# A change to a kernel

A Trainium2 kernel in Tile for eight cores. Each change is traced through the code before it is run; then its result is given, and at the end why.

## The inputs

From the reference program:

~~~python
D_MODEL = 1024
BATCH = 1
SEQ = 2048
DEPTH = 1
GRID_W = 64
CTX_LEN = 256
HEAD_DIM = 64
D_MIX = D_MODEL
A_WIDTH = D_MIX // 4
B_WIDTH = 3 * D_MIX // 8
C_WIDTH = D_MIX - A_WIDTH - B_WIDTH
A_BLOCKS = A_WIDTH // HEAD_DIM
B_HEADS = B_WIDTH // HEAD_DIM
C_HEADS = C_WIDTH // HEAD_DIM
CONV_W = 4
CONV_PAD_LEFT = 2
LRU_C = 8.0
GLA_RANK = 16
GLA_TAU = 16.0
CHUNK = 64
D_FF = 4 * D_MODEL
POS_BASE = 10000.0
EPS = 1e-6
SPLIT_SIZES = [A_WIDTH] * 2 + [B_WIDTH] * 4 + [GLA_RANK] + [C_WIDTH] * 4 + [C_HEADS] * 4
D_IN = sum(SPLIT_SIZES)
kernel_name = "hybrid_rglru_gla_mlstm_dit"
_drawn_inputs = setup_float32
def setup_float32(seed: int = 0) -> dict:
    key = jax.random.key(0)
    ks = jax.random.split(key, 24)
    def nrm(k, shape, s):
        return s * jax.random.normal(k, shape, jnp.float32)
    x = nrm(ks[0], (BATCH, SEQ, D_MODEL), 1.0)
    c = nrm(ks[1], (BATCH, D_MODEL), 1.0)
    ctx = nrm(ks[2], (BATCH, CTX_LEN, D_MODEL), 1.0)
    c_ctx = nrm(ks[3], (D_MODEL,), 1.0)
    ada_w = nrm(ks[4], (DEPTH, D_MODEL, 6 * D_MODEL), D_MODEL ** -0.5)
    ada_b = nrm(ks[5], (DEPTH, 6 * D_MODEL), 0.01)
    norm1_g = 1.0 + nrm(ks[6], (DEPTH, D_MODEL), 0.02)
    norm2_g = 1.0 + nrm(ks[7], (DEPTH, D_MODEL), 0.02)
    w_in = nrm(ks[8], (DEPTH, D_MODEL, D_IN), D_MODEL ** -0.5)
    conv_w = nrm(ks[9], (DEPTH, CONV_W, A_WIDTH), CONV_W ** -0.5)
    conv_b = nrm(ks[10], (DEPTH, A_WIDTH), 0.01)
    lru_gate_w = nrm(ks[11], (DEPTH, 2, 2, A_BLOCKS, HEAD_DIM, HEAD_DIM), HEAD_DIM ** -0.5)
    lru_gate_b = nrm(ks[12], (DEPTH, 2, 2, A_WIDTH), 0.01)
    p = jax.random.uniform(ks[13], (DEPTH, 2, A_WIDTH), jnp.float32, 0.9, 0.999)
    lru_lambda = jnp.log(p) - jnp.log1p(-p)
    gla_w2 = nrm(ks[14], (DEPTH, 2, GLA_RANK, B_WIDTH), GLA_RANK ** -0.5)
    gla_b2 = 2.0 + nrm(ks[15], (DEPTH, 2, B_WIDTH), 0.1)
    i_bias = nrm(ks[16], (DEPTH, 2, C_HEADS), 0.1)
    f_bias = jnp.linspace(3.0, 6.0, C_HEADS, dtype=jnp.float32) + nrm(ks[17], (DEPTH, 2, C_HEADS), 0.1)
    mlstm_gate_b = jnp.stack([i_bias, f_bias], axis=2)
    head_norm_g = 1.0 + nrm(ks[18], (DEPTH, D_MIX), 0.02)
    w_out = nrm(ks[19], (DEPTH, D_MIX, D_MODEL), D_MIX ** -0.5)
    mlp_w1 = nrm(ks[20], (DEPTH, D_MODEL, D_FF), D_MODEL ** -0.5)
    mlp_w2 = nrm(ks[21], (DEPTH, D_FF, D_MODEL), D_FF ** -0.5)
    final_g = 1.0 + nrm(ks[22], (D_MODEL,), 0.02)
    return {"x": x, "c": c, "ctx": ctx, "c_ctx": c_ctx, "ada_w": ada_w, "ada_b": ada_b,
            "norm1_g": norm1_g, "norm2_g": norm2_g, "w_in": w_in, "conv_w": conv_w, "conv_b": conv_b,
            "lru_gate_w": lru_gate_w, "lru_gate_b": lru_gate_b, "lru_lambda": lru_lambda,
            "gla_w2": gla_w2, "gla_b2": gla_b2, "mlstm_gate_b": mlstm_gate_b, "head_norm_g": head_norm_g,
            "w_out": w_out, "mlp_w1": mlp_w1, "mlp_w2": mlp_w2, "final_g": final_g}
def setup_float32(seed=0):
    import zlib
    import numpy as np
    out = dict(_drawn_inputs(seed))
    spreads = {}
    factors = {'ada_b': 2.709,
     'norm1_g': 3.212,
     'norm2_g': 11.104,
     'conv_b': 8.0,
     'lru_gate_b': 51.105,
     'head_norm_g': 22.028,
     'final_g': 8.161}
    for name, (base, spread) in spreads.items():
        noise = np.random.default_rng([zlib.crc32(name.encode()), seed]).standard_normal(out[name].shape)
        drawn = base * np.exp(spread * noise) if base else spread * noise
        out[name] = __import__('jax').numpy.asarray(drawn.astype(out[name].dtype))
    for name, factor in factors.items():
        out[name] = (out[name] * factor).astype(out[name].dtype)
    return out
def setup_inputs():
    return {k: jnp.asarray(v).astype(jnp.bfloat16) for k, v in setup_float32(0).items()}
~~~

## The kernel

This version passes the check below. Parts that the changes do not touch are left out, as marked.

~~~python
import math
import numpy as np
import ml_dtypes
import concourse.bass as bass
from concourse import mybir
from concourse.replica_groups import get_cc_xor_peer_info
BF = mybir.dt.bfloat16
F32 = mybir.dt.float32
AF = mybir.ActivationFunctionType
ALU = mybir.AluOpType
AX = mybir.AxisListType
GROUPS = [list(range(8))]
NPBF = ml_dtypes.bfloat16
NT = 294
L0 = 2
C0 = 261
LR = 290
EPS = 1e-6
def input_shard_spec():
    s = ("core_a", "core_b", "hbm")
    return {"ada_w": (None, None, s), "ada_b": (None, s)}
def _consts():
# ... lines 23 to 32 left out
    def tab(idx):
        a = (np.float32(idx) * freqs).astype(np.float32)
        return np.concatenate([np.sin(a), np.cos(a)]).astype(np.float32)
    def hl(v):
        hi = v.astype(NPBF).astype(np.float32)
        return hi, v - hi
# ... lines 39 to 93 left out
def kernel(tc, ins, outs):
    nc = tc.nc
    V, A, T, G = nc.vector, nc.scalar, nc.tensor, nc.gpsimd
    out = outs[0]
    cbn, co, cfn, fo, rtn, pcn = _consts()
    cb_d = [nc.inline_tensor(x, name="cst_bf%d" % i) for i, x in enumerate(cbn)]
# ... lines 100 to 102 left out
    pid = nc.sync.partition_id()
    def dma(o, i):
        nc.sync.dma_start(out=o, in_=i)
    def dmaa(o, i):
        nc.scalar.dma_start(out=o, in_=i)
    def tt(o, a, b, op, e=V):
        e.tensor_tensor(out=o, in0=a, in1=b, op=op)
    def ts(o, a, s1, s2, op0, op1=None, e=V):
        if op1 is None:
            e.tensor_scalar(out=o, in0=a, scalar1=s1, scalar2=None, op0=op0)
        else:
            e.tensor_scalar(out=o, in0=a, scalar1=s1, scalar2=s2, op0=op0, op1=op1)
    def stt(o, a, s, b, op0, op1):
        V.scalar_tensor_tensor(out=o, in0=a, scalar=s, in1=b, op0=op0, op1=op1)
    tanhs = []
    NOSYNC = mybir.DependencyInfo(mybir.DependencyClass.NoSync, mybir.DependencyReason.DATA)
    def act(o, i, f, bias=0.0, scale=1.0, accum=None):
        kw = {} if accum is None else dict(accum_out=accum)
        x = A.activation(o, i, f, bias=bias, scale=scale, **kw)
        if f == AF.Tanh:
            tanhs.append(x)
    def mm(o, l, r, st, sp):
        T.matmul(o, lhsT=l, rhs=r, start=st, stop=sp)
    with tc.sbuf_pool(name="w", bufs=1) as W, tc.sbuf_pool(name="s", bufs=1) as P, \
            tc.psum_pool(name="ps", bufs=4) as PS, \
            tc.psum_pool(name="pp", bufs=4) as PJ:
        def ps(shape, dt=F32):
            return PS.tile(shape, dt, name="ps", tag="ps")
        def pj(shape, dt=F32):
            return PJ.tile(shape, dt, name="pj", tag="pj")
        def table(i):
            return A.add_instruction(mybir.InstLoadActFuncSet(
                act_func_set_id=i, name=nc.get_next_instruction_name(), engine=mybir.EngineType.Activation))
        table(6)
        vecs = P.tile([32, 128], BF, name="vecs")
        vecs2 = P.tile([64, 128], BF, name="vecs2")
        V.memset(vecs[:], 0.0)
        V.memset(vecs2[:], 0.0)
        VR = {}
        vn = [0, 0]
        def vec(key, ap, n, g=1):
            VR[key] = (g, vn[g])
            dma((vecs, vecs2)[g][vn[g]:vn[g] + n, :], ap)
            vn[g] += n
        cbt = [P.tile([128, x.shape[1]], BF, name="cb%d" % i) for i, x in enumerate(cbn)]
        def C(k, rows=128):
            g, o, n = co[k]
            return cbt[g][0:rows, o:o + n]
        def wt(i, shape, nm):
            return W.tile(shape, BF, name=nm, tag="a%d" % i)
        vec("c", ins["c"][0].rearrange("(j p) -> j p", p=128), 8, 0)
        vec("cc", ins["c_ctx"].rearrange("(j p) -> j p", p=128), 8, 0)
        vec("adab", ins["ada_b"][0].rearrange("(j p) -> j p", p=128), 6, 0)
        dma(cbt[0][:], cb_d[0][:, :])
        rt = P.tile([12, 512], BF, name="rt", tag="lf")
        dma(rt[:], rt_d[bass.ds(pid, 1), :, :].squeeze(0))
        dma(cbt[1][:], cb_d[1][:, :])
        xb = wt(4, [128, 2, 1024], "xb")
        x3b = wt(5, [38, 1024], "x3b")
        dma(x3b[2:34, :], ins["ctx"][0, bass.ds(pid * 32, 32), :])
        dma(x3b[0:2, :], ins["ctx"][0, bass.ds((pid * 32 + 254) % 256, 2), :])
        dma(x3b[34:35, :], ins["ctx"][0, bass.ds((pid * 32 + 32) % 256, 1), :])
        dma(x3b[35:37, :], ins["x"][0, bass.ds((pid * 256 + 2046) % 2048, 2), :])
        dma(x3b[37:38, :], ins["x"][0, bass.ds((pid * 256 + 256) % 2048, 1), :])
        for t in range(2):
            dma(xb[:, t, :], ins["x"][0, bass.ds(pid * 256 + t * 128, 128), :])
        adaw = [wt(6, [128, 8, 384], "adaw0"), wt(7, [128, 8, 384], "adaw1")]
        ada_src = ins["ada_w"][0].rearrange("(j p) n -> p j n", p=128)
# ... lines 171 to 174 left out
        wsm = W.tile([128, 8, 40], BF, name="wsm")
        dma(wsm[:, :, 0:16], win[:, :, 2048:2064])
        dma(wsm[:, :, 16:40], win[:, :, 3600:3624])
        w2p = P.tile([32, 2, 384], BF, name="w2p", tag="w2p")
# ... lines 179 to 181 left out
        gbb = P.tile([128, 1], BF, name="gbb")
# ... lines 183 to 193 left out
        pc = P.tile([128, 40], F32, name="pc")
        cf = P.tile([128, cfn.shape[1]], F32, name="cf")
        def CF(k):
            o, n = fo[k]
            return cf[:, o:o + n]
        mine = P.tile([128, 6, 2], F32, name="mine")
        gbias = P.tile([128, 1], F32, name="gbias")
        onecol = P.tile([128, 1], F32, name="onecol")
        V.memset(onecol[:], 1.0)
        epsc = P.tile([128, 1], F32, name="epsc")
        V.memset(epsc[:], EPS)
        tiny = P.tile([128, 1], F32, name="tiny")
        V.memset(tiny[:], 1e-30)
        def rstd_of(ss, n, shape):
            r = P.tile(shape, F32, name="rstd", tag="rstd%d" % shape[1], bufs=2)
            act(r[:], ss, AF.Ln, bias=epsc[0:shape[0]], scale=1.0 / n)
            act(r[:], r[:], AF.Exp, scale=-0.5)
            return r
        vf = P.tile([128, 96], F32, name="vf")
        def vecT(g):
            vv, n = (vecs, vecs2)[g], (32, 64)[g]
            pv = ps([128, 128], BF)
            T.transpose(pv[:, 0:n], vv[:], C("ident")[0:n, 0:n])
            V.tensor_copy(vf[:, 32 * g:32 * g + n], pv[:, 0:n])
        vecT(0)
        def VF(k, n):
            g, o = VR[k]
            return vf[:, 32 * g + o:32 * g + o + n]
        cact = P.tile([128, 2, 8], BF, name="cact")
        ce = P.tile([128, 16], F32, name="ce")
# ... lines 224 to 227 left out
        hT = P.tile([128, 8, NT], BF, name="hT", tag="hT")
        x32 = P.tile([128, 2, 1024], F32, name="x32")
        pts, xfs, xns = {}, {}, {}
        for t in (2, 0, 1):
            n = 38 if t == 2 else 128
            src = x3b[:] if t == 2 else xb[:, t, :]
            if t == 2:
                x3f = P.tile([38, 1024], F32, name="x3f", tag="q1")
# ... lines 236 to 252 left out
        for t in (2, 0, 1):
            n = 38 if t == 2 else 128
            xf = xfs[t]
            ss = P.tile([128, 1], F32, name="ss", tag="ss", bufs=2)
            junk = P.tile([128, 1024], BF, name="junk", tag="junk")
            act(junk[0:n, :], xf, AF.Square, accum=ss[0:n])
            r = rstd_of(ss[0:n], 1024, [n, 1])
            xn = P.tile([128, 1024], BF, name="xn", tag="t2k", bufs=3)
# ... lines 261 to 269 left out
        mods = P.tile([128, 8, 12], F32, name="mods")
        with tc.collective(replica_groups=GROUPS, shared_outs=[mods[:]], sems=1) as cc:
            (r,) = cc.sems
            inc = cc.remote_dma_broadcast_einops(
                mods[:], mine[:].rearrange("p a b -> p (a b)"), remote_sem=r, repeat="R p f -> S p R f")
            cc.wait_inc(r, inc, acquire=[mods[:]])
        for x in (cf, cbt[2], pc):
            V.tensor_copy(x[0:1, 0:1], mine[0:1, 0, 0:1])
# ... lines 278 to 280 left out
        selp = P.tile([128, 12, 64], BF, name="selp")
        G.tensor_copy(selp[:], C("oh").unsqueeze(2).to_broadcast([128, 12, 64]))
        selpf = P.tile([128, 12, 64], F32, name="selpf", tag="Y")
# ... lines 284 to 294 left out
        wg = P.tile([128, 8, 128], BF, name="wg")
        V.memset(wg[:], 0.0)
        lgw = ins["lru_gate_w"][0].rearrange("d g (t hh) i e -> hh i (d g t) e", hh=2)
        for hh in range(2):
# ... lines 299 to 303 left out
        def mod(m, v):
            return modv[:, m * 8:(m + 1) * 8, v]
        vecT(1)
        s1 = P.tile([128, 2, 8], F32, name="s1")
        h1 = P.tile([128, 2, 8], F32, name="h1")
# ... lines 309 to 311 left out
        s2 = P.tile([128, 8], F32, name="s2")
        stt(s2[:], mod(4, 0), 1.0, VF("n2", 8), ALU.add, ALU.mult)
        for t in (2, 0, 1):
            pt = pts[t]
            if t == 2:
                def bc(x, m):
                    return x.unsqueeze(2).to_broadcast([128, 8, m])
                for (o, a, m, v) in ((259, 0, 35, 1), (0, 35, 2, 0), (258, 37, 1, 0)):
                    tmp = P.tile([128, 8, 35], F32, name="htmp", tag="htmp", bufs=1)
# ... lines 321 to 329 left out
        def bcast_mods():
            gsrc = P.tile([128, 16], BF, name="gsrc")
            for i, m in enumerate((2, 5)):
                V.tensor_copy(gsrc[:, 8 * i:8 * i + 8], mod(m, 0))
            pg = ps([16, 128], BF)
            T.transpose(pg[:], gsrc[:], C("ident"))
            grow = P.tile([16, 128], BF, name="grow")
            V.tensor_copy(grow[:], pg[:])
            res = []
            for i, tag in enumerate(("tr", "g2b")):
                gb = P.tile([128, 1024], BF, name="gb%d" % i, tag=tag)
                for hf in range(2):
                    pg = ps([128, 512])
                    for j4 in range(4):
                        j = i * 8 + hf * 4 + j4
                        mm(pg[:, j4 * 128:(j4 + 1) * 128], C("ident")[0:16, j:j + 1].to_broadcast([16, 128]), grow[:], True, True)
                    A.copy(gb[:, hf * 512:(hf + 1) * 512], pg[:])
                res.append(gb)
            return res
        sp = P.tile([128, 4], F32, name="sp")
        spt = P.tile([128, 4], F32, name="spt")
        act(spt[:], VF("lam", 4), AF.Abs)
        act(spt[:], spt[:], AF.Exp, scale=-1.0)
        act(spt[:], spt[:], AF.Ln, bias=onecol[:])
        stt(sp[:], VF("lam", 4), 0.0, spt[:], ALU.min, ALU.subtract)
        ts(sp[:], sp[:], -4.0, None, ALU.mult)
        nsp = P.tile([128, 4], F32, name="nsp")
        ts(nsp[:], sp[:], -1.0, None, ALU.mult)
        dgc = P.tile([128, 8, 128], BF, name="dgc", tag="t2k", bufs=3)
        for j in range(8):
            ts(dgc[:, j, :], C("ident"), VF("cw", 8)[:, j:j + 1], None, ALU.mult)
        V.tensor_copy(gbias[:], gbb[:])
        ts(gbias[0:32, :], CF("ident")[0:32, 22:23], gbias[0:32, :], None, ALU.add)
        wm = P.tile([128, 8, 128], BF, name="wm", tag="qi")
        V.memset(wm[:], 0.0)
        for (o, a, n) in ((6, 0, 16), (64, 16, 6), (96, 22, 6), (0, 28, 6), (32, 34, 6)):
            V.tensor_copy(wm[:, :, o:o + n], wsm[:, :, a:a + n])
        NF = 291
        def projT(w, a, c0=L0, n=NF):
            p = pj([128, 512])
            for k in range(8):
                mm(p[:, 0:n], w[:, k, a:a + 128], hT[:, k, c0:c0 + n], k == 0, k == 7)
            return p
        CT = C0 - L0
        pmisc = projT(wm, 0)
        mrow = P.tile([128, 288], F32, name="mrow")
        act(mrow[:, 0:256], pmisc[:, 0:256], AF.Identity, bias=gbias[:])
        act(mrow[:, 256:288], pmisc[:, CT:CT + 32], AF.Identity, bias=gbias[:])
        lrb = P.tile([32, 288], BF, name="lrb")
        V.tensor_copy(lrb[:], mrow[0:32, :])
        msg2 = P.tile([128, 36], F32, name="msg2")
        R = 38
        lf = P.tile([R, 288], F32, name="lf", tag="lf")
        lt = P.tile([R, 288], F32, name="lt", tag="lt")
# ... lines 384 to 387 left out
        Fc = P.tile([R, 288], F32, name="Fc")
# ... lines 389 to 392 left out
        gs = P.tile([R, 288], F32, name="gs")
        tt(gs[:], mrow[64:64 + R, :], Fc[:], ALU.subtract)
        gmx = P.tile([R, 2], F32, name="gmx")
        V.reduce_max(gmx[:, 0:1], gs[:, 0:256], axis=AX.X)
        V.reduce_max(gmx[:, 1:2], gs[:, 256:288], axis=AX.X)
        st = P.tile([R, 4], F32, name="st")
# ... lines 399 to 409 left out
        ngm = P.tile([R, 2], F32, name="ngm")
        ts(ngm[:], gmx[:], -1.0, None, ALU.mult)
        ee = P.tile([R, 288], BF, name="ee")
# ... lines 413 to 418 left out
        eeT = P.tile([128, 3, R], BF, name="eeT")
# ... lines 420 to 424 left out
        gT = P.tile([128, 2, R], F32, name="gT")
        V.tensor_copy(gT[:], pg[:, :, 0:R])
        mid = P.tile([128, 6, 2], F32, name="mid")
        strt = P.tile([128, 6], F32, name="strt")
        endd = P.tile([128, 6], F32, name="endd")
        cend = P.tile([128, 6], F32, name="cend")
        cst = P.tile([128, 6], F32, name="cst")
        cend16 = P.tile([128, 6], F32, name="cend16")
        eq = P.tile([128, 6, 256], BF, name="eq", tag="eq")
        ek = P.tile([128, 6, 256], BF, name="ek", tag="ek")
        ekc = P.tile([128, 6, 32], BF, name="ekc")
        for d in range(2):
            la = P.tile([128, 3, LR], F32, name="la", tag="la")
            Pc = P.tile([128, 3, LR], F32, name="Pc", tag="Pc")
            az = P.tile([128, 3, LR], F32, name="az", tag="az")
# ... lines 440 to 464 left out
            rel = P.tile([128, 3, 256], F32, name="rel", tag="az")
# ... lines 466 to 476 left out
        fe = P.tile([128, 3, 6, 2], F32, name="fe")
# ... lines 478 to 483 left out
        ev2 = P.tile([128, 8, 36], F32, name="ev2")
        with tc.collective(replica_groups=GROUPS, shared_outs=[ev2[:]], sems=1) as cc:
            (r,) = cc.sems
            inc = cc.remote_dma_broadcast_einops(ev2[:], msg2[:], remote_sem=r, repeat="R p f -> S p R f")
            cc.wait_inc(r, inc, acquire=[ev2[:]])
        xab = P.tile([128, 2, NT], BF, name="xab")
        for t in range(2):
# ... lines 491 to 494 left out
        xc = P.tile([128, 2, NF], BF, name="xc")
# ... lines 496 to 500 left out
        kbT = P.tile([128, 3, NF], BF, name="kbT", tag="kbT")
        kcT = P.tile([128, 3, NF], BF, name="kcT", tag="kcT")
        vb = P.tile([128, 3, 384], BF, name="vb", tag="vb")
        vc = P.tile([128, 3, 6, 65], BF, name="vc", tag="vc")
# ... lines 505 to 522 left out
        ve = P.tile([128, 3, 2, 6, 65], BF, name="ve", tag="ve")
# ... lines 524 to 527 left out
        ktok = P.tile([128, 3, 3, 128], BF, name="ktok", tag="ktok")
# ... lines 529 to 534 left out
        MC = 204
        msg3 = P.tile([128, 8, MC], BF, name="msg3", tag="m3")
# ... lines 537 to 541 left out
        def msgv(off):
            return msg3[:, :, off:off + 48].rearrange("p s (t c) -> p t s c", c=8)
        def mview(pt):
            return pt[:, :, 0:64].rearrange("p t (s c) -> p t s c", c=8)
        def m4(off, src):
            V.tensor_copy(msgv(off), mview(src))
# ... lines 548 to 556 left out
        kd = P.tile([128, 6, 288], BF, name="kd", tag="kd")
# ... lines 558 to 560 left out
        kdt = P.tile([128, 3, 6, 128], BF, name="kdt", tag="q2")
# ... lines 562 to 576 left out
        ut = P.tile([128, 2, 6, 64], F32, name="ut", tag="q1")
# ... lines 578 to 581 left out
        ux = P.tile([128, 6, 128], BF, name="ux")
        V.memset(ux[:], 0.0)
        for d in range(2):
            for hh in range(2):
                b = slice(64 * hh, 64 * hh + 64)
                tt(ux[b, d * 3:d * 3 + 3, 64 * hh:64 * hh + 64], pu[d][b, d * 3:d * 3 + 3, :],
                   fe[b, 2, d * 3:d * 3 + 3, 0:1].to_broadcast([64, 3, 64]), ALU.mult)
        rc3 = P.tile([128, 8, MC], BF, name="rc3", tag="rc3")
        with tc.collective(replica_groups=GROUPS, shared_outs=[rc3[:]], sems=1) as cc:
            (r,) = cc.sems
            inc = cc.remote_dma_broadcast_einops(rc3[:], msg3[:], remote_sem=r, rearrange="R p S f -> S p R f")
            cc.wait_inc(r, inc, acquire=[rc3[:]])
        qbT = P.tile([128, 3, 256], BF, name="qbT", tag="qbT")
        qcT = P.tile([128, 3, 256], BF, name="qcT")
        for (w, dst) in ((wl["qb"], qbT), (wl["qc"], qcT)):
            for p in range(3):
                pq = projT(w, p * 128, L0, 256)
                act(dst[:, p, :], pq[:, 0:256], AF.Copy, scale=0.125)
        Fs = P.tile([128, 12, 17], F32, name="Fs", tag="Fs")
        ms = P.tile([128, 6, 17], F32, name="ms")
# ... lines 602 to 604 left out
        evm = ev2[:, :, 0:24].rearrange("p r (t f) -> p f t r", f=4)
        def order(x, d):
            return x if d == 0 else x[:, :, ::-1]
        for d in range(2):
# ... lines 609 to 613 left out
        ma = P.tile([128, 6, 17], F32, name="ma")
        fl = "p a b -> p (a b)"
        V.tensor_tensor_scan(ma[:].rearrange(fl), Fs[:, 6:12, :].rearrange(fl), ms[:].rearrange(fl), 0.0, ALU.add, ALU.max)
        AA = P.tile([128, 12, 17], F32, name="AA")
        BB = P.tile([128, 6, 17], F32, name="BB")
# ... lines 619 to 626 left out
        for m in range(2):
            x_ = P.tile([128, 6, 8, 17], F32, name="AXf%d" % m, tag=("az", "ax1")[m])
# ... lines 629 to 631 left out
        def own(dst, src, n, nm):
            t_ = P.tile([128, 2 * n, 17], F32, name="own_" + nm)
            tt(t_[:].rearrange("p (d n) s -> p d n s", d=2), src.rearrange("p (d n) s -> p d n s", d=2),
               ohm.unsqueeze(2).to_broadcast([128, 2, n, 17]), ALU.mult)
            V.reduce_sum(dst, t_[:], axis=AX.X)
        mo = P.tile([128, 6], F32, name="mo")
# ... lines 638 to 642 left out
        mor = P.tile([R, 1], F32, name="mor")
        V.tensor_copy(mor[:], pmr[:])
        U8 = []
        for m in range(2):
            x_ = P.tile([128, 6, 8, 17], F32, name="U8%d" % m, tag=("la", "Pc")[m])
            V.memset(x_[:, :, :, 0:1], 0.0)
            U8.append(x_)
        for d in range(2):
            for (stp, off) in ((1, 96), (9, 0)):
                for m in range(2):
# ... lines 653 to 658 left out
                    else:
                        b = BB[:, 3 * d:3 * d + 3, stp:stp + 8]
                        if d:
                            b = b[:, :, ::-1]
                        tt(o, s, b.unsqueeze(2).to_broadcast([128, 3, 8, 8]), ALU.mult)
        fl3 = "p a b c -> p (a b c)"
        So = P.tile([128, 12, 8, 17], BF, name="So", tag="m3")
# ... lines 666 to 668 left out
        msg4 = P.tile([128, 8, 96], BF, name="msg4", tag="w2p")
        for m in range(2):
            for d in range(2):
                o = msg4[:, :, 48 * m + 24 * d:48 * m + 24 * d + 24].rearrange("p r (t c) -> p t c r", c=8)
                s = So[:, 6 * m + 3 * d:6 * m + 3 * d + 3, :, 8:16]
                if d:
# ... lines 675 to 679 left out
        rc4 = P.tile([128, 8, 96], BF, name="rc4", tag="kbT")
        with tc.collective(replica_groups=GROUPS, shared_outs=[rc4[:]], sems=1) as cc:
            (r,) = cc.sems
            inc = cc.remote_dma_broadcast_einops(rc4[:], msg4[:], remote_sem=r, rearrange="R p S f -> S p R f")
            cc.wait_inc(r, inc, acquire=[rc4[:]])
        with tc.issue_after(lastu.ins), tc.issue_after(lastscan.ins):
            with tc.issue_after(lastln.ins):
                hb = P.tile([128, 8], F32, name="hb")
                ts(hb[:], VF("lgb", 8), 0.5, None, ALU.mult)
                tr = P.tile([128, 4, NF], BF, name="tr", tag="tr")
                ti = P.tile([128, 4, NF], BF, name="ti", tag="ti")
                rs = P.tile([128, 2, 4], F32, name="rs")
                aa = P.tile([128, 4, NF], F32, name="aa", tag="aa")
                tu = P.tile([128, 4, NF], BF, name="tu", tag="tu")
                V.memset(tr[:], 0.0)
                for d in range(2):
                    for t in range(2):
                        i = d * 2 + t
                        pr = ps([128, 512])
                        mm(pr[:, 0:NF], wg[:, d * 4 + t, :], xc[:, t, :], True, True)
                        act(tr[:, i, 0:256], pr[:, 0:256], AF.Tanh, bias=hb[:, d * 4 + t:d * 4 + t + 1], scale=0.5, accum=rs[:, 0, i:i + 1])
                        act(tr[:, i, CT:CT + 32], pr[:, CT:CT + 32], AF.Tanh, bias=hb[:, d * 4 + t:d * 4 + t + 1], scale=0.5, accum=rs[:, 1, i:i + 1])
                        pi = ps([128, 512])
                        mm(pi[:, 0:NF], wg[:, d * 4 + 2 + t, :], xc[:, t, :], True, True)
                        act(ti[:, i, :], pi[:, 0:NF], AF.Tanh, bias=hb[:, d * 4 + 2 + t:d * 4 + 3 + t], scale=0.5)
                        act(tu[:, i, :], tr[:, i, :], AF.Tanh, bias=sp[:, i:i + 1], scale=sp[:, i:i + 1])
                        act(aa[:, i, :], tr[:, i, :], AF.Exp, bias=nsp[:, i:i + 1], scale=nsp[:, i:i + 1])
            Mx = P.tile([R, 256], F32, name="Mx", tag="lf")
# ... lines 708 to 710 left out
            M2 = P.tile([102, 256], BF, name="M2")
            V.memset(M2[:], 0.0)
            ts(M2[0:R, :], Mx[:], -1.0, None, ALU.mult)
            stt(M2[64:64 + R, :], Mx[:], -1.0, M2[0:R, :], ALU.mult, ALU.subtract)
            em = P.tile([R, 256], F32, name="em", tag="lt")
            tt(em[:], Mx[:], Fc[:, 0:256], ALU.add)
# ... lines 717 to 720 left out
            emT = P.tile([128, 2, R], F32, name="emT")
            V.tensor_copy(emT[:], pem[:, :, 0:R])
            qd = P.tile([128, 6, 256], BF, name="qd")
            qi = P.tile([128, 6, 256], BF, name="qi", tag="qi")
# ... lines 725 to 730 left out
            stm = P.tile([128, 6, 4, 128], BF, name="stm", tag="q2")
            for h in range(6):
# ... lines 733 to 735 left out
                for d in range(2):
                    for c in range(2):
                        sl = slice(c * 128, (c + 1) * 128)
                        mm(pss[:, d * 2 + c, :], kd[b, d * 3 + p, sl], qd[b, d * 3 + p, sl], True, True)
                tt(stm[:, h].rearrange("p a b -> p (a b)"), pss[:].rearrange("p a b -> p (a b)"), C("mask4"), ALU.mult)
            with tc.issue_after(lastln.ins):
                gT2 = P.tile([128, 8, 256], BF, name="gT2", tag="q1")
                hg = VF("hg", 8)
                hgh = P.tile([128, 8], F32, name="hgh")
                ts(hgh[:], hg, 0.5, None, ALU.mult)
                for j in range(8):
                    w, a = ((wl["ga"], j), (wl["gb"], j - 2), (wl["oc"], j - 5))[0 if j < 2 else 1 if j < 5 else 2]
                    pg = projT(w, a * 128, L0, 256)
                    th = P.tile([128, 256], F32, name="th", tag="tm", bufs=3)
                    if j < 2:
                        xg = P.tile([128, 256], F32, name="xg", tag="tm", bufs=3)
                        act(xg[:], pg[:, 0:256], AF.Copy)
                        x2 = P.tile([128, 256], F32, name="x2g", tag="tm", bufs=3)
# ... lines 754 to 769 left out
            qin = P.tile([128, 6, 256], BF, name="qin", tag="eq")
            eb = P.tile([128, 6, 256], BF, name="eb", tag="ek")
# ... lines 772 to 777 left out
            for h in range(6):
# ... lines 779 to 784 left out
                for d in range(2):
# ... lines 786 to 790 left out
                    for q in range(3):
                        isd = q in dg
                        mm(pd[:, q, :], sel, M2[:, ln[q] * 128:(ln[q] + 1) * 128], True, not isd)
                        if isd:
                            mm(pd[:, q, :], C("ident"), mneg[:, d * 128:(d + 1) * 128], False, True)
                    dd = P.tile([128, 3, 128], BF, name="dd", tag="dd", bufs=3)
                    k1 = 2 if d == 0 else 1
                    row = 32 * d + h
                    act(dd[:, 0:k1, :], pd[:, 0:k1, :], AF.Exp, bias=gT[:, 0, row:row + 1])
                    act(dd[:, k1:3, :], pd[:, k1:3, :], AF.Exp, bias=gT[:, 1, row:row + 1])
                    tt(wml[d][:, h].rearrange("p a b -> p (a b)"), pq[:, d:d + 3, :].rearrange("p a b -> p (a b)"),
                       dd[:].rearrange("p a b -> p (a b)"), ALU.mult)
            bx = P.tile([128, 4, NF], BF, name="bx", tag="bx")
            act(bx[:], aa[:], AF.Square)
            stt(tu[:], bx[:], 1.0, tu[:], ALU.add, ALU.mult)
        L6 = table(6)
        for x in tanhs:
            tc.add_manual_dep(L6.ins, x.ins.name, NOSYNC, reason="table order")
        after = tc.issue_after(L6.ins)
        after.__enter__()
        act(tu[:], tu[:], AF.Ln, bias=tiny[:], scale=0.25)
        act(tu[:], tu[:], AF.Exp, scale=0.5)
        for d in range(2):
            stt(bx[:, 2 * d:2 * d + 2, :], ti[:, 2 * d:2 * d + 2, :], 1.0, xc[:], ALU.add, ALU.mult)
        tt(bx[:], bx[:], tu[:], ALU.mult)
        hl = P.tile([128, 4, 288], BF, name="hl", tag="tr")
        for i in range(4):
            for (o, a, n) in ((0, 0, 256), (256, CT, 32)):
                ov, av, bv = hl[:, i, o:o + n], aa[:, i, a:a + n], bx[:, i, a:a + n]
                if i >= 2:
                    ov, av, bv = ov[:, ::-1], av[:, ::-1], bv[:, ::-1]
                V.tensor_tensor_scan(ov, av, bv, 0.0, ALU.mult, ALU.add)
        lru = P.tile([128, 16], F32, name="lru")
        ts(rs[:, 0, :], rs[:, 0, :], 256.0, None, ALU.add)
        ts(rs[:, 1, :], rs[:, 1, :], 32.0, None, ALU.add)
        tt(rs[:], rs[:], nsp[:].unsqueeze(1).to_broadcast([128, 2, 4]), ALU.mult)
        act(lru[:, 0:8], rs[:].rearrange("p a b -> p (a b)"), AF.Exp)
        V.tensor_copy(lru[:, 8:10], hl[:, 0:2, 255])
        V.tensor_copy(lru[:, 10:12], hl[:, 2:4, 0])
        V.tensor_copy(lru[:, 12:14], hl[:, 0:2, 287])
        V.tensor_copy(lru[:, 14:16], hl[:, 2:4, 256])
        evl = P.tile([128, 8, 16], F32, name="evl")
        with tc.collective(replica_groups=GROUPS, shared_outs=[evl[:]], sems=1) as cc:
            (r,) = cc.sems
            inc = cc.remote_dma_broadcast_einops(evl[:], lru[:], remote_sem=r, repeat="R p f -> S p R f")
            cc.wait_inc(r, inc, acquire=[evl[:]])
        nus = P.tile([128, 6, 17], F32, name="nus")
        V.memset(nus[:, :, 0:1], 0.0)
        las = P.tile([128, 2, 4, 17], F32, name="las")
        V.memset(las[:, :, :, 0:1], 0.0)
        for d in range(2):
            for (stp, x) in ((1, 1), (9, 0)):
                s = rc3[:, :, 192 + 6 * x + 3 * d:192 + 6 * x + 3 * d + 3].rearrange("p r t -> p t r")
                b = order(BB[:, 3 * d:3 * d + 3, stp:stp + 8], d)
                tt(order(nus[:, 3 * d:3 * d + 3, stp:stp + 8], d), s, b, ALU.mult)
                for q in range(2):
                    s = evl[:, :, 8 * q + 4 * x + 2 * d:8 * q + 4 * x + 2 * d + 2].rearrange("p r t -> p t r")
                    V.tensor_copy(order(las[:, q, 2 * d:2 * d + 2, stp:stp + 8], d), s)
        no = P.tile([128, 6, 17], F32, name="no")
        V.tensor_tensor_scan(no[:].rearrange(fl), AA[:, 6:12, :].rearrange(fl), nus[:].rearrange(fl), 0.0, ALU.mult, ALU.add)
        lo = P.tile([128, 4, 17], F32, name="lo")
        V.tensor_tensor_scan(lo[:].rearrange(fl), las[:, 0].rearrange(fl), las[:, 1].rearrange(fl), 0.0, ALU.mult, ALU.add)
        nprev = P.tile([128, 6], F32, name="nprev")
        own(nprev[:], no[:], 3, "n")
        h0 = P.tile([128, 4], F32, name="h0")
        own(h0[:], lo[:], 2, "h")
        hh_ = P.tile([128, 4, 256], BF, name="hh", tag="tu")
        for i in range(4):
            ov, av, bv = hh_[:, i, :], aa[:, i, 0:256], bx[:, i, 0:256]
            if i >= 2:
                ov, av, bv = ov[:, ::-1], av[:, ::-1], bv[:, ::-1]
            V.tensor_tensor_scan(ov, av, bv, h0[:, i:i + 1], ALU.mult, ALU.add)
        ya = P.tile([128, 2, 256], BF, name="ya", tag="ti")
        tt(ya[:], hh_[:, 0:2, :], hh_[:, 2:4, :], ALU.add)
        Sb = P.tile([128, 6, 128], BF, name="Sb", tag="kcT")
        Cb = P.tile([128, 6, 130], BF, name="Cb", tag="qbT")
        V.memset(Sb[:], 0.0)
        V.memset(Cb[:], 0.0)
        for hh in range(2):
            b = slice(64 * hh, 64 * hh + 64)
            s = rc4[b, :, 0:48].rearrange("p r (t c) -> p t r c", c=8)
            act(Sb[b, :, 64 * hh:64 * hh + 64].rearrange("p t (r c) -> p t r c", c=8), s, AF.Copy)
            s = rc4[b, :, 48:96].rearrange("p r (t c) -> p t r c", c=8)
            V.tensor_copy(Cb[b, :, 65 * hh:65 * hh + 64].rearrange("p t (r c) -> p t r c", c=8), s)
            V.tensor_copy(Cb[b, :, 65 * hh + 64], nprev[b, :])
        wos = ins["w_out"][0].rearrange("(j p) n -> p j n", p=128)
        wout = []
        for i in range(3):
            n = min(3, 8 - 3 * i)
            w = wt((0, 1, 8)[i], [128, n, 1024], "wo%d" % i)
            dma(w[:], wos[:, 3 * i:3 * i + n, :])
            wout.append(w)
        h2T = P.tile([128, 8, 256], BF, name="h2T", tag="hT")
        g1b, g2b = bcast_mods()
        yns = []
        for c in range(2):
# ... lines 887 to 912 left out
            den = P.tile([128, 2, 6], F32, name="den", tag="den", bufs=2)
            den2 = P.tile([128, 2, 6], F32, name="den2", tag="den2", bufs=2)
# ... lines 915 to 921 left out
            yc = P.tile([128, 2, 6, 64], F32, name="yc", tag=("ve", "kd")[c])
            for d in range(2):
                tt(yc[:, d], pCv[d][:, :, 0:64], den[:, d, :].unsqueeze(2).to_broadcast([128, 6, 64]), ALU.mult)
            Y = P.tile([128, 1024], F32, name="Y", tag=("Y", "aa")[c])
# ... lines 926 to 931 left out
            sq = P.tile([128, 1024], BF, name="sq", tag="junk")
            act(sq[:], Y[:], AF.Square)
            s16 = P.tile([128, 16], F32, name="s16", tag="s16", bufs=2)
            V.reduce_sum(s16[:], sq[:].rearrange("p (h e) -> p h e", e=64), axis=AX.X)
            r16 = rstd_of(s16[:], 64, [128, 16])
            yn = P.tile([128, 16, 64], BF, name="yn", tag=("la", "Pc")[c])
            tt(yn[:], Y[:].rearrange("p (h e) -> p h e", e=64), r16[:].unsqueeze(2).to_broadcast([128, 16, 64]), ALU.mult)
            yns.append(yn)
        for c in range(2):
# ... lines 941 to 946 left out
            yT = P.tile([128, 8, 128], BF, name="yT", tag="t2k", bufs=3)
            tt(yT[:], pt[:], gT2[:, :, sl], ALU.mult)
            xx = x32[:, c, :]
            for hf in range(2):
# ... lines 951 to 954 left out
                tm = P.tile([128, 512], F32, name="tm", tag="tm", bufs=3)
                tt(tm[:], po[:], g1b[:, nsl], ALU.mult)
                tt(xx[:, nsl], xx[:, nsl], tm[:], ALU.add)
        for c in range(2):
            sl = slice(c * 128, (c + 1) * 128)
            xx = x32[:, c, :]
            ss = P.tile([128, 1], F32, name="ss", tag="ss", bufs=2)
            junk = P.tile([128, 1024], BF, name="junk", tag="junk")
            act(junk[:], xx, AF.Square, accum=ss[:])
            r = rstd_of(ss[:], 1024, [128, 1])
            xn = P.tile([128, 1024], BF, name="xn", tag="t2k", bufs=3)
# ... lines 966 to 975 left out
        fg = P.tile([128, 1024], BF, name="fg", tag="ktok")
        dma(fg[:], ins["final_g"].rearrange("(o n) -> o n", o=1).to_broadcast([128, 1024]))
        uT = [P.tile([128, 8, 256], BF, name="uT%d" % i, tag=("q1", "q2", "aa", "ve")[i]) for i in range(4)]
# ... lines 979 to 989 left out
        for i in range(11):
# ... lines 991 to 993 left out
            else:
                w = P.tile([128, n, 1024], BF, name="w2_%d" % i, tag="Y")
            dma(w[:], w2s[:, 3 * i:3 * i + n, :])
            w2t.append(w)
        LAG = 4
        for i in range(11 + LAG):
            for c, p in ((0, i), (1, i - LAG)):
                if not 0 <= p < 11:
                    continue
                for f in range(3 * p, min(3 * p + 3, 32)):
# ... lines 1004 to 1006 left out
                    ur = P.tile([128, 128], BF, name="ur", tag="ur", bufs=3)
# ... lines 1008 to 1010 left out
        og = [[P.tile([128, 1024], BF, name="og%d%d" % (c, q), tag=ogt[7 * c + q]) for q in range(7)] for c in range(2)]
# ... lines 1012 to 1015 left out
        with tc.collective(replica_groups=GROUPS, shared_outs=[x[:] for y in og for x in y], sems=3) as cc:
            for c in range(2):
                xx = x32[:, c, :]
                s2h = P.tile([128, 2], F32, name="s2h", tag="s2h", bufs=2)
                for hf in range(2):
# ... lines 1021 to 1024 left out
                    tm = P.tile([128, 512], F32, name="tm", tag="tm", bufs=3)
                    tt(tm[:], pacc[:], g2b[:, nsl], ALU.mult)
                    tt(xx[:, nsl], xx[:, nsl], tm[:], ALU.add)
                    junk = P.tile([128, 512], BF, name="junk", tag="junk")
                    act(junk[:], xx[:, nsl], AF.Square, accum=s2h[:, hf:hf + 1])
                xg0 = P.tile([128, 512], F32, name="xg0", tag="tm", bufs=3)
# ... lines 1031 to 1033 left out
                yo = P.tile([128, 1024], BF, name="yo", tag="t2k", bufs=3)
                act(yo[:, 0:512], xg0[:], AF.Copy, scale=r[:])
                stt(yo[:, 512:1024], xx[:, 512:1024], r[:], fg[:, 512:1024], ALU.mult, ALU.mult)
                for pi, (a, b) in enumerate((((0, 1024),), ((0, 512), (512, 1024)))[c]):
                    sem = cc.sems[c + pi]
                    for arm in tc.SwitchCoreId([mybir.EngineType.Pool]):
# ... lines 1040 to 1045 left out
                        else:
                            cc.wait_entry_barrier(synchronizes=[])
                            n = 0
                            for q in range(1, 8):
                                n += get_cc_xor_peer_info(core + q, q, node_id_4=arm.node_id_4).peer_dma_mask.bit_count()
                            cc.wait_inc(sem, n, acquire=[x[:, a:b] for x in og[c]])
                    dma(out[0, c * 128:(c + 1) * 128, a:b], yo[:, a:b])
                    for q in range(7):
# ... lines 1054 to 1056 left out
~~~

## The check

Each version is built for the chip and then run in the instruction-level simulator with its race detector on. The run must end, and the outputs must be finite and agree with the reference within bounds. A version can fail by a data race, a semaphore race, a deadlock, NaN or inf, wrong values, a read of memory that it has not written, or a refusal by the build. The simulator fills memory that was never written with NaN and refuses most reads of bytes that still belong to an earlier tile. Tile gives a tile its slot at its first write; tiles of one tag take their slots in the order in which the code first writes them, while other ready work may be reordered; a deadlock over slots is found when the kernel is built.

## Change 1, to the kernel above

~~~diff
--- before.py
+++ after.py
@@ -144,7 +144,7 @@
             VR[key] = (g, vn[g])
             dma((vecs, vecs2)[g][vn[g]:vn[g] + n, :], ap)
             vn[g] += n
-        cbt = [P.tile([128, x.shape[1]], BF, name="cb%d" % i) for i, x in enumerate(cbn)]
+        cbt = [P.tile([128, 1024 if i == 1 else x.shape[1]], BF, name="cb%d" % i) for i, x in enumerate(cbn)]
         def C(k, rows=128):
             g, o, n = co[k]
             return cbt[g][0:rows, o:o + n]
@@ -156,7 +156,7 @@
         dma(cbt[0][:], cb_d[0][:, :])
         rt = P.tile([12, 512], BF, name="rt", tag="lf")
         dma(rt[:], rt_d[bass.ds(pid, 1), :, :].squeeze(0))
-        dma(cbt[1][:], cb_d[1][:, :])
+        dma(cbt[1][:, 0:cbn[1].shape[1]], cb_d[1][:, :])
         xb = wt(4, [128, 2, 1024], "xb")
         x3b = wt(5, [38, 1024], "x3b")
         dma(x3b[2:34, :], ins["ctx"][0, bass.ds(pid * 32, 32), :])
@@ -336,7 +336,7 @@
             grow = P.tile([16, 128], BF, name="grow")
             V.tensor_copy(grow[:], pg[:])
             res = []
-            for i, tag in enumerate(("tr", "g2b")):
+            for i, tag in enumerate(("tr", "cb1")):
                 gb = P.tile([128, 1024], BF, name="gb%d" % i, tag=tag)
                 for hf in range(2):
                     pg = ps([128, 512])
@@ -358,6 +358,20 @@
         dgc = P.tile([128, 8, 128], BF, name="dgc", tag="t2k", bufs=3)
         for j in range(8):
             ts(dgc[:, j, :], C("ident"), VF("cw", 8)[:, j:j + 1], None, ALU.mult)
+        NP = 292
+        tr = P.tile([128, 4, NP], BF, name="tr", tag="tr")
+        aa = P.tile([128, 4, NP], F32, name="aa", tag="aa")
+        tu = P.tile([128, 4, NP], BF, name="tu", tag="tu")
+        bx = P.tile([128, 4, NP], BF, name="bx", tag="bx")
+        for (x, v) in ((tr, 0.0), (aa, 0.0), (bx, 0.0)):
+            G.memset(x[:, :, 256:259], v)
+            G.memset(x[:, :, 291:292], v)
+        Cb = P.tile([128, 6, 130], BF, name="Cb")
+        G.memset(Cb[:], 0.0)
+        hb = P.tile([128, 8], F32, name="hb")
+        ts(hb[:], VF("lgb", 8), 0.5, None, ALU.mult)
+        hgh = P.tile([128, 8], F32, name="hgh")
+        ts(hgh[:], VF("hg", 8), 0.5, None, ALU.mult)
         V.tensor_copy(gbias[:], gbb[:])
         ts(gbias[0:32, :], CF("ident")[0:32, 22:23], gbias[0:32, :], None, ALU.add)
         wm = P.tile([128, 8, 128], BF, name="wm", tag="qi")
@@ -591,6 +605,48 @@
             (r,) = cc.sems
             inc = cc.remote_dma_broadcast_einops(rc3[:], msg3[:], remote_sem=r, rearrange="R p S f -> S p R f")
             cc.wait_inc(r, inc, acquire=[rc3[:]])
+        Sb = P.tile([128, 6, 128], BF, name="Sb", tag="ktok")
+        G.memset(Sb[:], 0.0)
+        rs = P.tile([128, 2, 4], F32, name="rs")
+        lru = P.tile([128, 16], F32, name="lru")
+        hl = P.tile([128, 4, NP], BF, name="hl", tag="tr")
+        ti = P.tile([128, 4, NP], BF, name="ti", tag="ti")
+        with tc.issue_after(lastln.ins):
+            for d in range(2):
+                for t in range(2):
+                    i = d * 2 + t
+                    pr = ps([128, 512])
+                    mm(pr[:, 0:NF], wg[:, d * 4 + t, :], xc[:, t, :], True, True)
+                    act(tr[:, i, 0:256], pr[:, 0:256], AF.Tanh, bias=hb[:, d * 4 + t:d * 4 + t + 1], scale=0.5, accum=rs[:, 0, i:i + 1])
+                    act(tr[:, i, CT:CT + 32], pr[:, CT:CT + 32], AF.Tanh, bias=hb[:, d * 4 + t:d * 4 + t + 1], scale=0.5, accum=rs[:, 1, i:i + 1])
+                    pi = ps([128, 512])
+                    mm(pi[:, 0:NF], wg[:, d * 4 + 2 + t, :], xc[:, t, :], True, True)
+                    act(ti[:, i, 0:NF], pi[:, 0:NF], AF.Tanh, bias=hb[:, d * 4 + 2 + t:d * 4 + 3 + t], scale=0.5)
+                    act(tu[:, i, :], tr[:, i, :], AF.Tanh, bias=sp[:, i:i + 1], scale=sp[:, i:i + 1])
+                    for (a, b) in ((0, 256), (CT, CT + 32)):
+                        act(aa[:, i, a:b], tr[:, i, a:b], AF.Exp, bias=nsp[:, i:i + 1], scale=nsp[:, i:i + 1])
+            a2_ = P.tile([128, 4, NP], BF, name="asq", tag="tr")
+            act(a2_[:], aa[:], AF.Square)
+            stt(tu[:], a2_[:], 1.0, tu[:], ALU.add, ALU.mult)
+            lrus = []
+            lrus.append(A.activation(tu[:], tu[:], AF.Sqrt, scale=0.25))
+            for d in range(2):
+                stt(ti[:, 2 * d:2 * d + 2, 0:NF], ti[:, 2 * d:2 * d + 2, 0:NF], 1.0, xc[:], ALU.add, ALU.mult)
+            for (a, b) in ((0, 256), (CT, NF)):
+                tt(bx[:, :, a:b], ti[:, :, a:b], tu[:, :, a:b], ALU.mult)
+            for d in range(2):
+                o, a, b = (x[:, 2 * d:2 * d + 2, :].rearrange("p a b -> p (a b)") for x in (hl, aa, bx))
+                if d:
+                    o, a, b = o[:, ::-1], a[:, ::-1], b[:, ::-1]
+                V.tensor_tensor_scan(o, a, b, 0.0, ALU.mult, ALU.add)
+            ts(rs[:, 0, :], rs[:, 0, :], 256.0, None, ALU.add)
+            ts(rs[:, 1, :], rs[:, 1, :], 32.0, None, ALU.add)
+            tt(rs[:], rs[:], nsp[:].unsqueeze(1).to_broadcast([128, 2, 4]), ALU.mult)
+            act(lru[:, 0:8], rs[:].rearrange("p a b -> p (a b)"), AF.Exp)
+            V.tensor_copy(lru[:, 8:10], hl[:, 0:2, 255])
+            V.tensor_copy(lru[:, 10:12], hl[:, 2:4, 0])
+            V.tensor_copy(lru[:, 12:14], hl[:, 0:2, 290])
+            V.tensor_copy(lru[:, 14:16], hl[:, 2:4, 259])
         qbT = P.tile([128, 3, 256], BF, name="qbT", tag="qbT")
         qcT = P.tile([128, 3, 256], BF, name="qcT")
         for (w, dst) in ((wl["qb"], qbT), (wl["qc"], qcT)):
@@ -666,7 +722,8 @@
         for m in range(2):
             sl = slice(6 * m, 6 * m + 6)
             lastscan = V.tensor_tensor_scan(So[:, sl].rearrange(fl3), AXf[m][:].rearrange(fl3), U8[m][:].rearrange(fl3), 0.0, ALU.mult, ALU.add)
-        msg4 = P.tile([128, 8, 96], BF, name="msg4", tag="w2p")
+        msg4 = P.tile([128, 8, 128], BF, name="msg4", tag="w2p")
+        V.tensor_copy(msg4[:, :, 96:128].bitcast(F32), lru[:].unsqueeze(1).to_broadcast([128, 8, 16]))
         for m in range(2):
             for d in range(2):
                 o = msg4[:, :, 48 * m + 24 * d:48 * m + 24 * d + 24].rearrange("p r (t c) -> p t c r", c=8)
@@ -677,33 +734,12 @@
                     act(o, s, AF.Copy)
                 else:
                     V.tensor_copy(o, s)
-        rc4 = P.tile([128, 8, 96], BF, name="rc4", tag="kbT")
+        rc4 = P.tile([128, 8, 128], BF, name="rc4", tag="kbT")
         with tc.collective(replica_groups=GROUPS, shared_outs=[rc4[:]], sems=1) as cc:
             (r,) = cc.sems
             inc = cc.remote_dma_broadcast_einops(rc4[:], msg4[:], remote_sem=r, rearrange="R p S f -> S p R f")
             cc.wait_inc(r, inc, acquire=[rc4[:]])
         with tc.issue_after(lastu.ins), tc.issue_after(lastscan.ins):
-            with tc.issue_after(lastln.ins):
-                hb = P.tile([128, 8], F32, name="hb")
-                ts(hb[:], VF("lgb", 8), 0.5, None, ALU.mult)
-                tr = P.tile([128, 4, NF], BF, name="tr", tag="tr")
-                ti = P.tile([128, 4, NF], BF, name="ti", tag="ti")
-                rs = P.tile([128, 2, 4], F32, name="rs")
-                aa = P.tile([128, 4, NF], F32, name="aa", tag="aa")
-                tu = P.tile([128, 4, NF], BF, name="tu", tag="tu")
-                V.memset(tr[:], 0.0)
-                for d in range(2):
-                    for t in range(2):
-                        i = d * 2 + t
-                        pr = ps([128, 512])
-                        mm(pr[:, 0:NF], wg[:, d * 4 + t, :], xc[:, t, :], True, True)
-                        act(tr[:, i, 0:256], pr[:, 0:256], AF.Tanh, bias=hb[:, d * 4 + t:d * 4 + t + 1], scale=0.5, accum=rs[:, 0, i:i + 1])
-                        act(tr[:, i, CT:CT + 32], pr[:, CT:CT + 32], AF.Tanh, bias=hb[:, d * 4 + t:d * 4 + t + 1], scale=0.5, accum=rs[:, 1, i:i + 1])
-                        pi = ps([128, 512])
-                        mm(pi[:, 0:NF], wg[:, d * 4 + 2 + t, :], xc[:, t, :], True, True)
-                        act(ti[:, i, :], pi[:, 0:NF], AF.Tanh, bias=hb[:, d * 4 + 2 + t:d * 4 + 3 + t], scale=0.5)
-                        act(tu[:, i, :], tr[:, i, :], AF.Tanh, bias=sp[:, i:i + 1], scale=sp[:, i:i + 1])
-                        act(aa[:, i, :], tr[:, i, :], AF.Exp, bias=nsp[:, i:i + 1], scale=nsp[:, i:i + 1])
             Mx = P.tile([R, 256], F32, name="Mx", tag="lf")
             V.memset(Mx[:], 0.0)
             V.tensor_tensor_scan(Mx[0:6, :], gs[0:6, 0:256], gs[0:6, 0:256], mor[0:6], ALU.max, ALU.max)
@@ -741,8 +777,6 @@
             with tc.issue_after(lastln.ins):
                 gT2 = P.tile([128, 8, 256], BF, name="gT2", tag="q1")
                 hg = VF("hg", 8)
-                hgh = P.tile([128, 8], F32, name="hgh")
-                ts(hgh[:], hg, 0.5, None, ALU.mult)
                 for j in range(8):
                     w, a = ((wl["ga"], j), (wl["gb"], j - 2), (wl["oc"], j - 5))[0 if j < 2 else 1 if j < 5 else 2]
                     pg = projT(w, a * 128, L0, 256)
@@ -800,40 +834,7 @@
                     act(dd[:, k1:3, :], pd[:, k1:3, :], AF.Exp, bias=gT[:, 1, row:row + 1])
                     tt(wml[d][:, h].rearrange("p a b -> p (a b)"), pq[:, d:d + 3, :].rearrange("p a b -> p (a b)"),
                        dd[:].rearrange("p a b -> p (a b)"), ALU.mult)
-            bx = P.tile([128, 4, NF], BF, name="bx", tag="bx")
-            act(bx[:], aa[:], AF.Square)
-            stt(tu[:], bx[:], 1.0, tu[:], ALU.add, ALU.mult)
-        L6 = table(6)
-        for x in tanhs:
-            tc.add_manual_dep(L6.ins, x.ins.name, NOSYNC, reason="table order")
-        after = tc.issue_after(L6.ins)
-        after.__enter__()
-        act(tu[:], tu[:], AF.Ln, bias=tiny[:], scale=0.25)
-        act(tu[:], tu[:], AF.Exp, scale=0.5)
-        for d in range(2):
-            stt(bx[:, 2 * d:2 * d + 2, :], ti[:, 2 * d:2 * d + 2, :], 1.0, xc[:], ALU.add, ALU.mult)
-        tt(bx[:], bx[:], tu[:], ALU.mult)
-        hl = P.tile([128, 4, 288], BF, name="hl", tag="tr")
-        for i in range(4):
-            for (o, a, n) in ((0, 0, 256), (256, CT, 32)):
-                ov, av, bv = hl[:, i, o:o + n], aa[:, i, a:a + n], bx[:, i, a:a + n]
-                if i >= 2:
-                    ov, av, bv = ov[:, ::-1], av[:, ::-1], bv[:, ::-1]
-                V.tensor_tensor_scan(ov, av, bv, 0.0, ALU.mult, ALU.add)
-        lru = P.tile([128, 16], F32, name="lru")
-        ts(rs[:, 0, :], rs[:, 0, :], 256.0, None, ALU.add)
-        ts(rs[:, 1, :], rs[:, 1, :], 32.0, None, ALU.add)
-        tt(rs[:], rs[:], nsp[:].unsqueeze(1).to_broadcast([128, 2, 4]), ALU.mult)
-        act(lru[:, 0:8], rs[:].rearrange("p a b -> p (a b)"), AF.Exp)
-        V.tensor_copy(lru[:, 8:10], hl[:, 0:2, 255])
-        V.tensor_copy(lru[:, 10:12], hl[:, 2:4, 0])
-        V.tensor_copy(lru[:, 12:14], hl[:, 0:2, 287])
-        V.tensor_copy(lru[:, 14:16], hl[:, 2:4, 256])
-        evl = P.tile([128, 8, 16], F32, name="evl")
-        with tc.collective(replica_groups=GROUPS, shared_outs=[evl[:]], sems=1) as cc:
-            (r,) = cc.sems
-            inc = cc.remote_dma_broadcast_einops(evl[:], lru[:], remote_sem=r, repeat="R p f -> S p R f")
-            cc.wait_inc(r, inc, acquire=[evl[:]])
+        evl = rc4[:, :, 96:128].bitcast(F32)
         nus = P.tile([128, 6, 17], F32, name="nus")
         V.memset(nus[:, :, 0:1], 0.0)
         las = P.tile([128, 2, 4, 17], F32, name="las")
@@ -854,18 +855,16 @@
         own(nprev[:], no[:], 3, "n")
         h0 = P.tile([128, 4], F32, name="h0")
         own(h0[:], lo[:], 2, "h")
-        hh_ = P.tile([128, 4, 256], BF, name="hh", tag="tu")
-        for i in range(4):
-            ov, av, bv = hh_[:, i, :], aa[:, i, 0:256], bx[:, i, 0:256]
-            if i >= 2:
-                ov, av, bv = ov[:, ::-1], av[:, ::-1], bv[:, ::-1]
-            V.tensor_tensor_scan(ov, av, bv, h0[:, i:i + 1], ALU.mult, ALU.add)
+        hh_ = P.tile([128, 4, NP], BF, name="hh", tag="tu")
+        V.tensor_copy(bx[:, 0, 291:292], h0[:, 1:2])
+        V.tensor_copy(bx[:, 2:4, 256], h0[:, 2:4])
+        for d in range(2):
+            o, a, b = (x[:, 2 * d:2 * d + 2, :].rearrange(fl) for x in (hh_, aa, bx))
+            if d:
+                o, a, b = o[:, ::-1], a[:, ::-1], b[:, ::-1]
+            V.tensor_tensor_scan(o, a, b, 0.0 if d else h0[:, 0:1], ALU.mult, ALU.add)
         ya = P.tile([128, 2, 256], BF, name="ya", tag="ti")
-        tt(ya[:], hh_[:, 0:2, :], hh_[:, 2:4, :], ALU.add)
-        Sb = P.tile([128, 6, 128], BF, name="Sb", tag="kcT")
-        Cb = P.tile([128, 6, 130], BF, name="Cb", tag="qbT")
-        V.memset(Sb[:], 0.0)
-        V.memset(Cb[:], 0.0)
+        tt(ya[:], hh_[:, 0:2, 0:256], hh_[:, 2:4, 0:256], ALU.add)
         for hh in range(2):
             b = slice(64 * hh, 64 * hh + 64)
             s = rc4[b, :, 0:48].rearrange("p r (t c) -> p t r c", c=8)
@@ -873,6 +872,11 @@
             s = rc4[b, :, 48:96].rearrange("p r (t c) -> p t r c", c=8)
             V.tensor_copy(Cb[b, :, 65 * hh:65 * hh + 64].rearrange("p t (r c) -> p t r c", c=8), s)
             V.tensor_copy(Cb[b, :, 65 * hh + 64], nprev[b, :])
+        L6 = table(6)
+        for x in tanhs + lrus:
+            tc.add_manual_dep(L6.ins, x.ins.name, NOSYNC, reason="table order")
+        after = tc.issue_after(L6.ins)
+        after.__enter__()
         wos = ins["w_out"][0].rearrange("(j p) n -> p j n", p=128)
         wout = []
         for i in range(3):
~~~

### Trace

1. The diff in order.
- `cbt[1]` widens to 1024 bf16 columns, and its DMA fills only the table's own width.
- `gb1` in `bcast_mods` moves from tag `g2b` to tag `cb1`.
- After `dgc`: `NP = 292`, tiles `tr`, `aa`, `tu`, `bx`, Pool memsets of columns 256:259 and 291:292, plus `Cb`, `hb`, `hgh`.
- After the `rc3` exchange: `Sb` on tag `ktok`, the whole LRU gate and local scan, `asq` and `hl` on tag `tr`, and a Sqrt.
- `msg4` and `rc4` go from 96 to 128 columns; `lru` is packed into 96:128 as fp32.
- The old gate block, the Ln/Exp root, the local scans and the `evl` collective go; `evl` becomes a view of `rc4`.
- The final scans become two flat scans seeded through padding columns.
- `L6` moves below the filling of `Sb` and `Cb`.

2. Constants. Is every read byte of `cbt[1]` written? The DMA writes `0:cbn[1].shape[1]`, and `C(k)` slices inside the table offsets. The rest is only read after `gb1` writes it, 0:512 then 512:1024. For that, `cbt[1]` must have no reader after `bcast_mods` that itself waits for `gb1`, directly or through other work. The helper reads `C("ident")`, as do later transposes. `_consts` is left out, so the group of `ident` is not shown. `vecT(0)` needs it first, and `cbt[0]` is the first constant table loaded, which suits group 0. `mask4` and `mneg` are read before `bcast_mods` in the printed lines. This stays an unseen dependency, not a fault found.

3. Coverage of the padded rows, with CT = 261 - 2 = 259. `tr`: Tanh writes 0:256 and 259:291, Pool writes 256:259 and 291:292, so all 292 columns exist before `tr[:, i, :]` is read. `aa`: the Exp loop writes the same two ranges and Pool the same pads. `bx`: `(0, 256), (CT, NF)` is 0:256 and 259:291, and pads are zero. `tu` is written whole per row. `ti` lacks column 291; its readers stop at NF = 291. Nothing unwritten is read.

4. Slots of tag `tr` (one buffer). `hl` is called before `asq`, but a slot goes by first write. The order is `tr` (Pool memset), `asq` (Square), `hl` (first scan), `gb0`. The last reader of `tr` is the Exp of i = 3, before Square. The last reader of `asq` is the `stt` into `tu`, before the scan. The last readers of `hl` are the four copies into `lru`, before `gb0`. No cycle. Tags `aa` and `bx` are now occupied from early on; the printed later users of `aa` (`Y` at c = 1, `uT`) come after the last scan. Omitted lines between cannot be judged.

5. Local scans. Forward, row 0: state starts at 0, column 255 holds the end of x, columns 256:258 have a = 0 and b = 0, so context starts from 0 at 259 and ends at 290. Column 291 clears the state, and row 1 starts from 0. Reverse begins at row 3 column 291 with state 0, runs 290 to 259, clears at 258:256, then runs 255 to 0. Row 2 column 291 clears again. The old ends 287 and 256 of the compact layout map to 259 + 31 = 290 and 259. The new copies read 290 and 259, matching.

6. Final scans. Forward: `h0[:, 0:1]` seeds row 0; at row 0 column 291, a = 0 and `bx[:, 0, 291:292]` = h0[1], so row 1 starts with h0[1]. Reverse: column 256 of rows 3 and 2 has a = 0 and b = h0[3], h0[2], so column 255 starts with the right seed. Row 3 column 0 passes to row 2 column 291, where a = 0 and b = 0. The pads 256:258 of rows 0 and 1 remain zero. Three seeds are rounded to bf16, comparable with the bf16 output. `ya` reads only 0:256. The writes to `bx` pads follow the local scan's reads, and Tile tracks that.

7. The root. `sp` = -4(min(lam,0) - ln(1+e^-|lam|)) is positive. With x = sp(1+tr), a = e^-x and (1 + a²)·tanh(x) = 1 - a². With tr at or above -1, x is at least 0, and at tr = -1 the affine gives exactly 0. Pads give tanh(sp), positive. Could Sqrt see a negative value and make NaN? No such input arises, and Sqrt of 0 is 0, so dropping `tiny` is harmless.

8. Table loads. Sqrt lies in another set than Tanh or Exp. The Trainium skill's ScalarE page says a function absent from the active set gives garbage without a fault, and that a compiler pass puts a load before each activation that needs one. The original Tanh calls had no explicit load either, so Sqrt is served alike. `L6` depends on `tanhs + lrus`, and later Ln and Exp are issued after it. The Exp for `lru` comes outside that set but gets its own load.

9. The merged exchange. `msg4[:, :, 96:128].bitcast(F32)` is [128, 8, 16], with start byte 192 and row pitch 256, both multiples of 4. `lru` is fully written: 0:8 by Exp, 8:16 by copies. Copying it into all eight destination slots makes the scatter a broadcast: `rc4[:, r, 96:128]` is rank r's `lru`. Columns 0:96 are written by the existing four copies. `evl` indices 8q+4x+2d stay within 16. The wait on `rc4` now covers `evl`. One question: low halves of the exponentials, viewed as bf16, may have NaN bit patterns. The DMA moves equal-dtype bytes without a cast, and the only reader uses fp32. Whether the simulator inspects the values a DMA moves is not shown, so a small risk remains.

10. `Sb` and `Cb`. `Sb` takes `ktok` after the state products preceding `rc3`; the memset covers all of it before the Copy fills the 64-wide halves. `fg` takes `ktok` afterwards, once the printed fill and the state products of loop c are past. `Cb` has its own tag and a full memset. `ktok` readers in omitted lines after the exchange cannot be seen; the printed later score products use `kd`.

11. Space. `tr`, `ti`, `tu`, `bx` go from 2328 to 2336 bytes and `aa` from 4656 to 4672, the same after 32-byte rounding. `Cb` adds 1568, `msg4` 512, `rc4` about 290; `evl` frees 512 and `g2b` 2048, while `cb1` grows to 2048 from an unseen size. The growth is at most about 2 KiB, and the total cannot be formed.

12. Order and engines. `hb` and `hgh` read `vf` after `vecT(1)`. `issue_after(lastln.ins)` now stands earlier; its assignment is in an omitted line, and the visible Ln work with gates belongs to the phases before it. The new PSUM tiles are each read promptly, so four `ps` buffers suffice. Pool only memsets SBUF. `fl` is used only after its definition; the early block spells out the string.

13. Weighing. The riskiest new access is the flat scan over padded rows; it is closed by the memsets of 256:259 and 291:292 with the writes of 0:256 and 259:291. The remaining doubts are unseen readers of `cb1`, early holding of tags, and the bf16 view of fp32 bits. No fault follows from the printed lines, so a pass is forecast.

Verdict before the run: it passes the check (chance of passing: 75 in 100).

### Result

The version produced NaN or inf.

~~~text
concourse.bass_interp.WorkerFailure: Worker process crashed during simulation: 1 (exit code 1), 3 (exit code 1), 7 (exit code 1)
Worker 1 raised bass_rust.NonfiniteError: msg4_1089 has 4 nan elements, 0.0244140625%
(The other workers' errors are in this exception's `raised`, and on stderr.)
~~~

## Trying a fix

Step 9 named it. Worker 1's percentage makes 4 elements one in 4096, so 16384 were counted: one [128, 128] slot of `msg4`. Its bf16 reading of `lru`'s fp32 exponentials can show NaN low halves. The repair sends finite bf16 high and remainder parts.

~~~diff
--- before.py
+++ after.py
@@ -724,5 +724,6 @@
             lastscan = V.tensor_tensor_scan(So[:, sl].rearrange(fl3), AXf[m][:].rearrange(fl3), U8[m][:].rearrange(fl3), 0.0, ALU.mult, ALU.add)
         msg4 = P.tile([128, 8, 128], BF, name="msg4", tag="w2p")
-        V.tensor_copy(msg4[:, :, 96:128].bitcast(F32), lru[:].unsqueeze(1).to_broadcast([128, 8, 16]))
+        V.tensor_copy(msg4[:, :, 96:112], lru[:].unsqueeze(1).to_broadcast([128, 8, 16]))
+        tt(msg4[:, :, 112:128], lru[:].unsqueeze(1).to_broadcast([128, 8, 16]), msg4[:, :, 96:112], ALU.subtract)
         for m in range(2):
             for d in range(2):
@@ -835,5 +836,6 @@
                     tt(wml[d][:, h].rearrange("p a b -> p (a b)"), pq[:, d:d + 3, :].rearrange("p a b -> p (a b)"),
                        dd[:].rearrange("p a b -> p (a b)"), ALU.mult)
-        evl = rc4[:, :, 96:128].bitcast(F32)
+        evl = rc4[:, :, 96:112]
+        evr = rc4[:, :, 112:128]
         nus = P.tile([128, 6, 17], F32, name="nus")
         V.memset(nus[:, :, 0:1], 0.0)
@@ -847,5 +849,6 @@
                 for q in range(2):
                     s = evl[:, :, 8 * q + 4 * x + 2 * d:8 * q + 4 * x + 2 * d + 2].rearrange("p r t -> p t r")
-                    V.tensor_copy(order(las[:, q, 2 * d:2 * d + 2, stp:stp + 8], d), s)
+                    sr = evr[:, :, 8 * q + 4 * x + 2 * d:8 * q + 4 * x + 2 * d + 2].rearrange("p r t -> p t r")
+                    tt(order(las[:, q, 2 * d:2 * d + 2, stp:stp + 8], d), s, sr, ALU.add)
         no = P.tile([128, 6, 17], F32, name="no")
         V.tensor_tensor_scan(no[:].rearrange(fl), AA[:, 6:12, :].rearrange(fl), nus[:].rearrange(fl), 0.0, ALU.mult, ALU.add)
~~~

Every element sent is now the bf16 value of a finite number, so no NaN pattern can arise from bits. The high part and remainder sum to about 16 significant bits in `las`, and the `hl` ends stay exact. No tile is added and `msg4` and `rc4` keep their sizes. The remaining risk lies in code after the exchange that the crash hid: the seeded flat scans, the moved `L6` and `gb1` on `cb1`. Chance of passing: 85 in 100.

The patched version passed the check.

The run confirms that sending `lru` as a bf16 part and its bf16 remainder clears the finite check, and that the code behind the crash passes in the simulator; it was not run on a chip. The patch only quiets the check, since the bitcast bytes would have been read back whole as fp32, and it keeps the exchange merged. It mends no wrong number, and gives up exact fp32 transport of the exponentials for about 16 significant bits. No other bitcast in the printed lines needs mending.

## Why change 1 failed

The rule is read from the message's count: the simulator tests what a DMA reads in the dtype of the view it is read through, whatever its bytes mean to the later reader, and the exchange reads `msg4[:]`, with no bitcast, as bf16. The fp32 view written by the copy, [128, 8, 16], also has 16384 elements, but `to_broadcast` would repeat a true NaN in `lru` in all eight slots and make the count a multiple of 8. The message reports 4, which fits one bf16 slot. Before the change `lru` went out as fp32 into the fp32 tile `evl`, and `msg4` held only bf16 numbers. A true NaN would have survived the split, so the passing run supports that the values were sound.

The Trainium skill's DMA page makes a plain copy a memcpy and a cast only where dtypes differ; both sides here are bf16. On a chip the bytes arrive intact, and only the checker objects.

The trace in hindsight. Step 9 asked the right question, then closed with "a small risk remains", on the ground that the simulator's inspection "is not shown". No count was made. A word's low half reads as bf16 NaN when bits 7 to 14 are all ones and bits 0 to 6 are not all zero, about one pattern in 258. The printed code puts 128 × 8 = 1024 exponentials into each slot of the message, so about four such patterns are expected on each core if the low bits are spread evenly, near certainty over eight cores. The printed check fails a kernel for NaN or inf, and both `msg4` and `rc4` are declared `BF` and named in the exchange without a bitcast. That justified weighing the bitcast as the leading danger.

Step 13 therefore ranked wrongly: it named the flat scan as the riskiest access and said "No fault follows from the printed lines". The padded scans, the seeds and the slot order of steps 3 to 6 recount correctly, as does the growth of at most about 2 KiB in step 11, and the patched version passed with all of them in place.

To carry over. When fp32 words are packed through `bitcast` into a bf16 tile that an exchange reads without a bitcast, count the words with nonzero low halves and expect about 1 in 258 of them to read as NaN in the simulator's finite check. Treat that as a checker failure even where the same-dtype copy keeps the bytes intact.
